# A change to a kernel

A Trainium2 kernel in raw Bass. Each change is traced through the code before it is run; then its result is given, and at the end why.

## The inputs

From the reference program:

~~~python
D_MODEL = 1024
BATCH = 1
SEQ = 256
DEPTH = 2
CHUNK = 64
N_MIXERS = 2
NORM_EPS = 1e-6
ATTN_HEADS = 16
ATTN_KV_HEADS = 4
ATTN_HEAD_DIM = 64
ATTN_GROUP = ATTN_HEADS // ATTN_KV_HEADS
ATTN_WINDOW = 128
WINDOW_CHUNKS = ATTN_WINDOW // CHUNK
ROPE_THETA = 10000.0
ATTN_IN_DIM = (ATTN_HEADS + 2 * ATTN_KV_HEADS) * ATTN_HEAD_DIM
HGRN_HEADS = 8
HGRN_KEY_DIM = D_MODEL // HGRN_HEADS
HGRN_VAL_DIM = D_MODEL // HGRN_HEADS
HGRN_IN_DIM = 4 * D_MODEL
PEER_HEADS = 8
PEER_N_KEYS = 128
PEER_N_EXPERTS = PEER_N_KEYS * PEER_N_KEYS
PEER_TOPK = 16
PEER_QUERY_DIM = 256
PEER_HALF = PEER_QUERY_DIM // 2
PEER_BLOCK = 128
N_ATTN_LAYERS = (DEPTH + N_MIXERS - 1) // N_MIXERS
N_HGRN_LAYERS = DEPTH // N_MIXERS
kernel_name = "hybrid_swa_hgrn2_peer_trunk"
_drawn_inputs = setup_inputs
def setup_inputs(seed: int = 0) -> dict:
    key = jax.random.key(seed)
    ks = jax.random.split(key, 16)
    f32 = jnp.float32
    nrm = lambda k, shape, scale: jax.random.normal(k, shape, f32) * scale
    return {
        'x': nrm(ks[0], (BATCH, SEQ, D_MODEL), 1.0),
        'mixer_norm': 1.0 + nrm(ks[1], (DEPTH, D_MODEL), 0.01),
        'attn_w_in': nrm(ks[2], (N_ATTN_LAYERS, D_MODEL, ATTN_IN_DIM), D_MODEL ** -0.5),
        'attn_sinks': nrm(ks[3], (N_ATTN_LAYERS, ATTN_HEADS), 0.5),
        'attn_w_out': nrm(ks[4], (N_ATTN_LAYERS, ATTN_HEADS * ATTN_HEAD_DIM, D_MODEL), (ATTN_HEADS * ATTN_HEAD_DIM) ** -0.5),
        'hgrn_w_in': nrm(ks[5], (N_HGRN_LAYERS, D_MODEL, HGRN_IN_DIM), D_MODEL ** -0.5),
        'hgrn_lb_raw': nrm(ks[6], (N_HGRN_LAYERS, HGRN_HEADS * HGRN_KEY_DIM), 0.5),
        'hgrn_out_norm': 1.0 + nrm(ks[7], (N_HGRN_LAYERS, HGRN_VAL_DIM), 0.01),
        'hgrn_w_out': nrm(ks[8], (N_HGRN_LAYERS, D_MODEL, D_MODEL), D_MODEL ** -0.5),
        'ffn_norm': 1.0 + nrm(ks[9], (DEPTH, D_MODEL), 0.01),
        'peer_w_q': nrm(ks[10], (DEPTH, D_MODEL, PEER_HEADS * PEER_QUERY_DIM), D_MODEL ** -0.5),
        'peer_sub_keys': nrm(ks[11], (DEPTH, PEER_HEADS, 2, PEER_N_KEYS, PEER_HALF), PEER_HALF ** -0.5),
        'peer_u': nrm(ks[12], (DEPTH, PEER_N_EXPERTS, D_MODEL), D_MODEL ** -0.5),
        'peer_v': nrm(ks[13], (DEPTH, PEER_N_EXPERTS, D_MODEL), D_MODEL ** -0.5),
        'final_norm': 1.0 + nrm(ks[14], (D_MODEL,), 0.01),
    }
def setup_inputs(seed=0):
    import zlib
    import numpy as np
    out = dict(_drawn_inputs(seed))
    spreads = {}
    factors = {'mixer_norm': 6.552,
     'attn_sinks': 8.0,
     'hgrn_out_norm': 42.442,
     'ffn_norm': 25.16,
     'peer_sub_keys': 2.669,
     'peer_u': 2.932,
     'final_norm': 33.047}
    for name, (base, spread) in spreads.items():
        noise = np.random.default_rng([zlib.crc32(name.encode()), seed]).standard_normal(out[name].shape)
        drawn = base * np.exp(spread * noise) if base else spread * noise
        out[name] = __import__('jax').numpy.asarray(drawn.astype(out[name].dtype))
    for name, factor in factors.items():
        out[name] = (out[name] * factor).astype(out[name].dtype)
    return out
~~~

## The kernel

This version passes the check below. Parts that the changes do not touch are left out, as marked.

~~~python
from contextlib import ExitStack
import numpy as np
import concourse.bass as bass
from concourse import mybir
F32 = mybir.dt.float32
U32 = mybir.dt.uint32
U8 = mybir.dt.uint8
ALU = mybir.AluOpType
ACT = mybir.ActivationFunctionType
AX = mybir.AxisListType.X
P = 128
TILES = 2
D = 1024
KT = D // P
EPS = 1e-6
HALF = 512
ITERS = 4
GQ, HD = 4, 64
QK = (GQ + 1) * HD
AW = (GQ + 2) * HD
AIN = KT * AW
# ... lines 22 to 25 left out
PH, KEYS, TOPK = 8, 128, 16
# ... lines 27 to 30 left out
RHC = RH * 2
RING = 8
# ... lines 33 to 59 left out
THIRD = (Pair(spread((20, 31)), 31, 32, spread((33, 38)) + (39, 42, 44, 46, 47), 43),
         Pair(spread((24, 30)), 30, 31, spread((32, 36)) + (37,) + spread((39, 43)) + (54,), 44),
         Pair(spread((11, 26)), 26, 27, tuple(range(28, 47, 2)), 41))
FOURTH = (Pair(spread((50, 66)), 66, 67, (68,) + spread((70, 73), (75, 80)) + (88,), 85),
# ... lines 64 to 70 stand in the diff
        self.engine, self.done, self.n = engine, done, 0
    def restart(self):
        self.engine.sem_clear(self.done)
        self.n = 0
# ... lines 75 to 82 left out
def bands(ap, n):
    return ap.rearrange("p (n w) -> p n w", n=n)
# ... lines 85 to 118 left out
def trunk(nc, x, cos, sin, masks_attn, masks_hgrn, ident_in, place_in, gains, mixer_gain, sinks, lb_raw, out_gain,
          attn_in, attn_out, hgrn_in, hgrn_out, route_w, experts, out):
    with ExitStack() as ctx:
# ... lines 122 to 125 left out
        def sem(name):
            return ctx.enter_context(nc.semaphore(name))
        ring = sb("ring", [P, RING * 2 * D])
        wmix = sb("wmix", [P, UNIT_HOMES + 1, 2 * D])
        wroute = sb("wroute", [P, ITERS, (KT + 1) * RHC * P])
        h = sb("h", [P, TILES, D])
        xn = sb("xn", [P, TILES, D])
        xTs = sb("xTs", [P, 2, KT, P])
# ... lines 134 to 147 left out
        ss = sb("ss", [P, 1])
# ... lines 149 to 152 left out
        rstd = sb("rstd", [P, 1])
        warm = sb("warm", [P, 2])
        rroute = sb("rroute", [P, TILES])
# ... lines 156 to 167 left out
        picks = sb("picks", [P, RHC, TOPK * TOPK])
        zeros = picks[:].rearrange("p c w -> p (c w)")
        grids = picks[:].bitcast(U32)
        cand, crest = picks[:, 0:RH, 0:PAIRS], picks[:, RH:RHC, 0:PAIRS]
# ... lines 172 to 182 left out
        def cut(room):
            at = [0]
            def part(words):
                at[0] += words
                assert at[0] <= room.shape[-1]
                return room[:, at[0] - words:at[0]]
            return part
        mix = sb("mix", [P, 3336])
        part = cut(mix)
        qkT_a = part(3 * P)
        vA = bands(part(ITERS * HD), ITERS)
        kA = bands(part(ITERS * CHUNK), ITERS)
        mx, mxs, nm, sink_d, sink_e, den, den_s, rden = (bands(part(2 * GQ), 2) for _ in range(8))
        cos_t, sin_t = bands(part(TILES * HD), TILES), bands(part(TILES * HD), TILES)
        amask = part(128 + 192)
        stash = bands(part(ITERS * AW), ITERS)
        part = cut(mix)
        hkq = part(4 * P)
        hk, hq = hkq[:, 0:2 * P], hkq[:, 2 * P:4 * P]
        sufpre = part(4 * P)
        suf, pre = sufpre[:, 0:2 * P], sufpre[:, 2 * P:4 * P]
        kq = bands(part(2 * 4 * P), 2)
        scT = part(2 * P)
        state = bands(part(ITERS * 2 * P), ITERS)
        hss = part(2)
# ... lines 208 to 221 stand in the diff
        pT = xTs[:, 0].rearrange("p k t -> p (k t)")
        prob = xn[:, 1].rearrange("p (g s) -> p g s", g=GQ)
        a_oT_slots, a_on_slots = prob[:, 0:2, CHUNK:CHUNK + P], prob[:, 2:4, CHUNK:CHUNK + P]
# ... lines 225 to 233 left out
        def a_oT(n):
            return a_oT_head if n < ITERS else a_oT_slots
        def in_fours(tile, k):
            return bands(xn[:, tile], HH)[:, :, k * P:(k + 1) * P]
# ... lines 238 to 253 left out
        acc = ps("acc", [P, D])
        y = ps("y", [P, D])
# ... lines 256 to 258 left out
        x0_in, x1_in, ident_sem = sem("x0_in"), sem("x1_in"), sem("ident_sem")
        rope_in, early_in, late_in = sem("rope_in"), sem("early_in"), sem("late_in")
        gain_in, gainT_in, gain_ready, gain_kept = sem("gain_in"), sem("gainT_in"), sem("gain_ready"), sem("gain_kept")
        wattn0_in = [sem(f"wattn0_in{g}") for g in range(ITERS)]
        wattn0_rest = sem("wattn0_rest")
        wout0_in = [sem(f"wout0_in{g}") for g in range(ITERS)]
        whgrn_in = [sem(f"whgrn_in{k}") for k in range(UNIT_PLACES)]
        whgrn_out_in = sem("whgrn_out_in")
        wroute_in = [sem(f"wroute_in{k}") for k in range(ITERS)]
        slot_in = [sem(f"slot_in{k}") for k in range(RING)]
# ... lines 269 to 275 stand in the diff
        half_rows, half_square, half_out = sem("half_rows"), sem("half_square"), sem("half_out")
        dots_ready, diag_ready, slots_free = sem("dots_ready"), sem("diag_ready"), sem("slots_free")
# ... lines 278 to 284 stand in the diff
        a_o, a_on_ready, a_oT_ps, a_oT_ready = sem("a_o"), sem("a_on_ready"), sem("a_oT_ps"), sem("a_oT_ready")
        a_outproj = sem("a_outproj")
        h_proj, h_act, h_gs, h_odd = sem("h_proj"), sem("h_act"), sem("h_gs"), sem("h_odd")
        h_factors, h_score = sem("h_factors"), sem("h_score")
        h_decayed, h_decayedT_ps, h_decayedT = sem("h_decayed"), sem("h_decayedT_ps"), sem("h_decayedT")
        h_o, h_sq, h_ims, h_rstd = sem("h_o"), sem("h_sq"), sem("h_ims"), sem("h_rstd")
        h_on_ready, h_oT_ps, h_oT_ready = sem("h_on_ready"), sem("h_oT_ps"), sem("h_oT_ready")
        h_outproj, unit_moved = sem("h_outproj"), sem("unit_moved")
        r_proj, r_qT, r_score, r_top = sem("r_proj"), sem("r_qT"), sem("r_score"), sem("r_top")
        r_done, r_gate, g_shift, g_exp = sem("r_done"), sem("r_gate"), sem("g_shift"), sem("g_exp")
        ROPE = ((cos_t, cos), (sin_t, sin))
        EARLY = ((amask, masks_attn), (sink_t[:], sinks.to_broadcast([P, 4 * GQ])))
# ... lines 297 to 303 stand in the diff
            if place < UNIT_HOMES:
                return wmix[:, place]
            if place == MOVED_PLACE:
                return wroute[:, 1, 0:2 * D]
# ... lines 308 to 316 stand in the diff
            return ring[:, k * 2 * D + D:(k + 1) * 2 * D]
        def own_tile(p):
            return p % 2
        def norm_at(p, tail):
            return 2 * p + 2 + tail
        def evacuations(p):
            return 2 * p + 1
        def banks0(g):
            return (ab[:, 0], ab[:, 1], cbank[:]) if g % 2 == 0 else (acc[:, 0:HALF], acc[:, HALF:D], rbank[:])
        def ahead_bank(g):
            return (acc[:, 0:HALF], acc[:, HALF:D], rbank[:], cbank[:])[g]
# ... lines 328 to 347 left out
        def _(sp):
            def load_unit(x):
                place, (j, half) = UNIT_PLACE[x], unit_part(x)
                tile, i = x // 16, x // 4 % ITERS
                if x < UNIT_HOMES:
                    sp.wait_ge(a_outproj, ITERS + 1 + x)
                elif place < UNIT_HOMES:
                    sp.wait_ge(h_proj, last_use_of_place(x) + 1)
                elif place == MOVED_PLACE:
                    sp.wait_ge(r_score, CHUNKS + 4)
                else:
                    sp.wait_ge(r_score, CHUNKS + (6 if place < UNIT_HOMES + 2 else 5))
                sp.dma_start(unit_weights(place), hgrn_in[heads_at(tile, i) * 2 + j][:, half * 2 * D:(half + 1) * 2 * D]).then_inc(whgrn_in[place], 16)
            def load_hgrn_out(tile, i):
                n = tile * ITERS + i
                if n > 0:
                    sp.wait_ge(h_outproj, n)
                else:
                    sp.wait_ge(a_outproj, 2 * ITERS)
                sp.dma_start(bands(wmix[:, UNIT_HOMES], HH), hgrn_out[heads_at(tile, i)]).then_inc(whgrn_out_in, 16)
            def load_route(layer, pair):
                if layer and pair == 0:
                    sp.wait_ge(r_score, CHUNKS + 3)
                elif layer and pair == 1:
# ... lines 372 to 381 stand in the diff
                for i in range(ITERS):
                    r = q - HEAD - HGRN_PERIOD * i
                    if r == 37 and i < ITERS - 1:
                        load_hgrn_out(tile, i + 1)
            sp.dma_start(h[:, 0], x[0]).then_inc(x0_in, 16)
            for to, of in ROPE:
                sp.dma_start(to, of).then_inc(rope_in, 16)
            half = AIN // 2
            sp.dma_start(win0(0)[:, 0:half], attn_in[0][:, 0:half]).then_inc(wattn0_in[0], 16)
            sp.dma_start(win0(0)[:, half:AIN], attn_in[0][:, half:AIN]).then_inc(wattn0_rest, 16)
            sp.wait_ge(x0_in, 16)
            sp.dma_start(win0(1), attn_in[1]).then_inc(wattn0_in[1], 16)
            sp.wait_ge(wattn0_rest, 16)
            sp.dma_start(win0(2), attn_in[2]).then_inc(wattn0_in[2], 16)
            sp.wait_ge(wattn0_in[1], 16)
            sp.dma_start(win0(3), attn_in[3]).then_inc(wattn0_in[3], 16)
            sp.dma_start(h[:, 1], x[1]).then_inc(x1_in, 16)
            sp.wait_ge(wattn0_in[2], 16)
            for g in range(ITERS):
# ... lines 401 to 415 stand in the diff
                    elif p == 2 and q == 15:
                        load_route(1, 3)
                    elif p == 2 and q == 36:
                        load_route(1, 2)
# ... lines 420 to 426 left out
                    if p == 3 and q == 5:
                        sp.wait_ge(norm_done, norm_at(3, 0) + 1)
                        sp.dma_start(out[0], xn[:, 0]).then_inc(out_done, 16)
            sp.wait_ge(norm_done, norm_at(3, 1) + 1)
            sp.dma_start(out[1][:, HALF:D], xn[:, 1, HALF:D]).then_inc(out_done, 16)
            sp.wait_ge(out_done, 16 * (TILES + 1))
        @block.gpsimd
        def _(pool):
# ... lines 435 to 437 left out
            pool.wait_ge(xT_ps, 4)
            pool.memset(prob[:, :, 0:CHUNK], 0.0).then_inc(cleared, 1)
            for n in range(PHASES * PER):
                q, k = n % PER, slot_of(n)
                if n == 0:
                    pool.wait_ge(first_eight_done, 1)
                elif n == TOPK // 2:
# ... lines 445 to 452 stand in the diff
                    pool.wait_ge(slots_free, tensor_rows(n - RING) + 1)
                late = n - PHASES * PER + 2
                if late < 0:
                    pool.indirect_dma_start(
                        out=ring[:, k * 2 * D:(k + 1) * 2 * D], out_offset=None, in_=experts,
# ... lines 458 to 468 left out
                ).then_inc(late_v[j], 16)
        @block.scalar
        def _(act):
# ... lines 472 to 479 stand in the diff
            def warm_table(k):
                act.wait_ge(warm_ready, 1)
                act.activation(warm[:, 1:2], warm[:, 0:1], ACT.Sqrt)
            def exps(n, w, source, to):
                g2 = n % 2
                act.wait_ge(a_nm, n + 1)
                for g in range(GQ):
                    act.activation(to(g), source(g), ACT.Exp, bias=nm[:, g2, g:g + 1], accum_out=den[:, g2, g:g + 1])
                act.activation(sink_e[:, g2], sink_d[:, g2], ACT.Exp).then_inc(a_exp, 1)
            def v0(g):
                act.wait_ge(a_proj, g + 1)
                copy(vA[:, g], banks0(g)[0][:, QK:AW]).then_inc(a_v, 1)
# ... lines 492 to 495 left out
            def exp0(g):
                side = sm[:, g % 2 * HALF:(g % 2 + 1) * HALF]
                exps(g, P, lambda c: bands(side, GQ)[:, c], lambda c: bands(side, GQ)[:, c])
            def pT0(g):
                act.wait_ge(a_pT_ps, g + 1)
                copy(pT_head[:, g % 2 * HALF:(g % 2 + 1) * HALF], banks0(g)[1]).then_inc(a_pT_act, 1)
            def oT0(g):
# ... lines 503 to 509 stand in the diff
                if r == 13:
                    act.wait_ge(a_qkT_ps, n + 1)
                    copy(qkT(n), ab[:, 1, 0:3 * P]).then_inc(a_qkT, 1)
# ... lines 513 to 520 left out
                elif r == 32:
                    act.wait_ge(a_oT_ps, n + 1)
                    copy(a_oT(n), bands(ab[:, 0, 256:512], 2)).then_inc(a_oT_ready, 1)
            def hgrn(tile, i, r):
                n = tile * ITERS + i
                if r == 14:
# ... lines 527 to 529 left out
                    act.activation(bands(xn[:, tile], HH)[:, :, 0:2 * P], ab[:, :, 0:2 * P], ACT.Tanh, scale=0.5)
# ... lines 531 to 537 left out
                elif r == 25 and tile == 0:
                    act.wait_ge(h_decayedT_ps, i + 1)
                    copy(k_decayedT(tile), bands(cbank[:, 0:2 * P], HH)).then_inc(h_decayedT, 1)
                elif r == 27:
                    act.wait_ge(h_o, n + 1)
                    for j in range(HH):
                        last = act.activation(h_on(tile)[:, j], cbank[:, 256 + j * P:256 + (j + 1) * P], ACT.Square, scale=0.5,
                                              accum_out=hss[:, j:j + 1])
# ... lines 546 to 551 left out
                elif r == 32:
                    act.wait_ge(h_oT_ps, n + 1)
                    copy(h_oT(tile), bands(cbank[:, 0:2 * P], HH), scale=ogain4[:]).then_inc(h_oT_ready, 1)
            def route_copy(u, c):
# ... lines 556 to 558 left out
                elif u % UNITS == 1:
                    copy(rqT[:, 2:4], bands(ab[:, 0], RHC)[:, 2:4]).then_inc(r_qT, 1)
                else:
                    copy(rqT[:], bands(rbank[:], RHC)).then_inc(r_qT, 1)
            def route_exp(u):
                hs, tile = heads_of(u), own_tile(u // UNITS)
                act.wait_ge(g_shift, u + 1)
                act.activation(ge[:, hs], cvs[:, hs], ACT.Exp, scale=rroute[:, tile:tile + 1]).then_inc(g_exp, 1)
# ... lines 567 to 582 left out
            def beside(p, q):
                tile = 1 - own_tile(p)
                if q == 2 and p:
                    act.wait_ge(h_ready, evacuations(p))
                    norm_squares(norm_at(p, 0), tile)
                elif q == 3 and p:
                    norm_sqrt(norm_at(p, 0), rstd[:])
                elif q == 6 and p == 3:
                    act.wait_ge(norm_done, norm_at(3, 0) + 1)
# ... lines 592 to 598 stand in the diff
                elif p == 0 and q == FIRST_HEAD_ONE[3] + 2:
                    route_exp(1)
                elif q == 85 and p == 0:
# ... lines 602 to 615 left out
                if p == 1 and FIRST_MOVE <= q < FIRST_MOVE + MOVES:
                    s = slice((q - FIRST_MOVE) * 2 * D // MOVES, (q - FIRST_MOVE + 1) * 2 * D // MOVES)
# ... lines 618 to 620 left out
                if q == MIXED + 2:
                    act.wait_ge(h_ready, evacuations(p) + 1)
                    norm_squares(norm_at(p, 1), tile)
                elif q == MIXED + 5:
                    norm_sqrt(norm_at(p, 1), rroute[:, tile:tile + 1])
# ... lines 626 to 637 left out
            for to, of in EARLY:
                act.dma_start(to, of).then_inc(early_in, 16)
            warm_table(0)
            act.wait_ge(x0_in, 16)
            norm_squares(0, 0)
            norm_sqrt(0, rstd[:])
# ... lines 644 to 661 left out
            pT0(3)
            act.wait_ge(x1_in, 16)
            norm_squares(1, 1)
# ... lines 665 to 671 stand in the diff
            stash_qkv(0)
            route_exp(0)
            stash_qkv(1)
# ... lines 675 to 681 left out
            act.activation(mix[:, 0:HALF], acc[:, 0:HALF], ACT.Square, accum_out=ss2[:, 0:1]).then_inc(half_square, 1)
            act.wait_ge(slots_free, tensor_rows(PHASES * PER))
            act.activation(mix[:, HALF:D], acc[:, HALF:D], ACT.Square, accum_out=ss2[:, 1:2]).then_inc(ss_ready, 1)
            norm_sqrt(norm_at(3, 1), rstd[:])
            act.wait_ge(rstd_ready, norm_at(3, 1) + 1)
            act.wait_ge(half_out, 1)
            link(copy(xn[:, 1, 0:HALF], xn[:, 1, 0:HALF], scale=rstd[:]))
            act.dma_start(out[1][:, 0:HALF], xn[:, 1, 0:HALF]).then_inc(out_done, 16)
        @block.vector
        def _(dve):
            link = InOrder(dve, dve_done)
            def norm_ims(k):
                dve.wait_ge(ss_ready, k + 1)
                link(dve.tensor_scalar(ms[:], ss[:], 1.0 / D, EPS, ALU.mult, ALU.add))
                dve.reciprocal(ims[:], ms[:]).then_inc(ims_ready, 1)
            def norm_scale(k, tile, by, sent):
# ... lines 698 to 703 stand in the diff
            def gained(k, side, row, half, source):
                dve.wait_ge(xT_ps, 2 * k + half + 1)
                ks = slice(4 * half, 4 * half + 4)
                dve.tensor_tensor(xTs[:, side, ks], source.rearrange("p (k t) -> p k t", k=4),
                                  gainT[:, row, ks].unsqueeze(2).broadcast_to([P, 4, P]), ALU.mult).then_inc(xT_mix if row < 2 else xT_route, 1)
            def add_up(tile, bank):
                dve.tensor_tensor(h[:, tile], h[:, tile], bank, ALU.add).then_inc(h_ready, 1)
            def rotate(n, tile, bank):
# ... lines 712 to 718 stand in the diff
                heads = [P, GQ + 1, HD // 2]
                c, sn = cos_t[:, tile].unsqueeze(1), sin_t[:, tile].unsqueeze(1)
                dve.tensor_tensor(bands(rot_c, GQ + 1), qk, c.broadcast_to([P, GQ + 1, HD]), ALU.mult)
                dve.tensor_tensor(bands(rot_s, GQ + 1)[:, :, 0:32], qk[:, :, 32:64], sn[:, :, 0:32].broadcast_to(heads), ALU.mult)
                link.mark(dve.tensor_tensor(bands(rot_s, GQ + 1)[:, :, 32:64], qk[:, :, 0:32], sn[:, :, 32:64].broadcast_to(heads), ALU.mult))
            def rotated(n):
                to, (rot_c, rot_s) = rqk(n), rot(n)
                link.hold()
                dve.tensor_tensor(to[:, 0:QK], rot_c, rot_s, ALU.add)
                dve.tensor_tensor(to[:, QK:QK + HD], rot_c[:, QK - HD:QK], rot_s[:, QK - HD:QK], ALU.add).then_inc(a_rope, 1)
            def shifts(n, i, source):
                g2 = n % 2
                sink = sink_t[:, i * GQ:(i + 1) * GQ]
# ... lines 732 to 734 left out
                dve.tensor_scalar(nm[:, g2], mxs[:, g2], -1.0, None, ALU.mult).then_inc(a_nm, 1)
# ... lines 736 to 740 left out
            def weigh(n, bank):
                dve.wait_ge(a_o, n + 1)
                dve.tensor_tensor(a_on(n).rearrange("p c (h d) -> p c h d", h=2), bank[:, 0:GQ * HD].rearrange("p (c h d) -> p c h d", c=2, h=2),
                                  rden[:, n % 2].rearrange("p (c h) -> p c h", c=2).unsqueeze(3).broadcast_to([P, 2, 2, HD]),
                                  ALU.mult).then_inc(a_on_ready, 1)
# ... lines 746 to 748 left out
            def mask0(g):
                dve.wait_ge(a_score, g + 1)
                side = bands(sm[:, g % 2 * HALF:(g % 2 + 1) * HALF], GQ)
                for half in range(2):
                    last = dve.scalar_tensor_tensor(side[:, half:GQ:2], bands(banks0(g)[2 - half][:, 0:2 * P], 2), HD ** -0.5,
                                                    amask[:, 0:128].unsqueeze(1).broadcast_to([P, 2, P]), ALU.mult, ALU.add)
                link(last)
                shifts(g, g, side)
            def attention(i, r):
# ... lines 758 to 763 left out
                elif r == 17:
                    dve.wait_ge(a_score, n + 1)
                    for half, bank in ((0, ab[:, 1]), (1, cbank[:])):
                        last = dve.scalar_tensor_tensor(
                            prob[:, half:GQ:2, 2 * P - w:2 * P], bands(bank[:, 0:2 * w], 2),
                            HD ** -0.5, amask[:, 128:320].unsqueeze(1).broadcast_to([P, 2, w]), ALU.mult, ALU.add)
# ... lines 770 to 775 left out
                elif r == 25:
                    dve.wait_ge(a_pT_ps, ITERS + 2 * i + 2)
                    dve.tensor_copy(pT[:, HALF:D], cbank[:]).then_inc(a_pT_dve, 1)
# ... lines 779 to 782 left out
            def produce(level):
                to = kq[:, level % 2]
                if level == 1:
                    dve.tensor_tensor(to[:, 2 * P:4 * P], hq, pre, ALU.mult).then_inc(h_factors, 1)
                else:
                    b = 1 << (level - 1)
                    dve.tensor_tensor(needed(to, b), needed(hkq, b), needed(sufpre, b), ALU.mult).then_inc(h_factors, 1)
# ... lines 790 to 803 left out
            def hgrn(tile, i, r):
                n = tile * ITERS + i
                if r == 15:
# ... lines 807 to 809 left out
                    dve.scalar_tensor_tensor(bands(hq, HH), tanh_q(tile), 1.0, ab[:, :, 0:P], ALU.add, ALU.mult).then_inc(h_factors, 1)
# ... lines 811 to 813 left out
                elif r == 16:
                    dve.scalar_tensor_tensor(gg(tile), gg(tile), 1.0, ab[:, :, 3 * P:4 * P], ALU.add, ALU.mult).then_inc(h_gs, 1)
# ... lines 816 to 820 left out
                elif r == 23:
                    link(consume(tile, i, 6))
                    if tile == 0:
                        dve.tensor_tensor(k_decayed(tile), bands(hk, HH), bands(suf, HH), ALU.mult).then_inc(h_decayed, 1)
                    else:
                        dve.tensor_tensor(kq[:, 0, 2 * P:4 * P], hq, pre, ALU.mult).then_inc(h_factors, 1)
# ... lines 827 to 832 left out
                elif r == 30:
# ... lines 834 to 836 left out
                    dve.tensor_tensor(h_on(tile), h_on(tile), gg(tile), ALU.mult).then_inc(h_on_ready, 1)
# ... lines 838 to 920 left out
            def compare(u):
                places(heads_of(u), slice(0, TOPK))
                cs, to, shape = grid_of(u)
                link.mark(dve.tensor_tensor(to, sid[:, cs].unsqueeze(2).broadcast_to(shape),
                                            cab[:, heads_of(u)].rearrange("p h c k -> p (h c) k").unsqueeze(3).broadcast_to(shape), ALU.bitwise_xor))
            def choose(u):
                hs = heads_of(u)
                p, count = u // UNITS, hs.stop - hs.start
                _, to, _ = grid_of(u)
# ... lines 930 to 938 left out
            def gates(u):
# ... lines 940 to 945 left out
                dve.tensor_tensor(gate[:, here].rearrange("p (h k) -> p h k", k=TOPK), ge[:, hs],
                                  ginv[:, hs].unsqueeze(2).broadcast_to([P, count, TOPK]), ALU.mult).then_inc(r_gate, count)
# ... lines 948 to 962 left out
            def later_eight():
# ... lines 964 to 970 left out
                link(dve.scalar_tensor_tensor(expert[:, 0, some], chosen[:, 0, 0, some], float(KEYS), chosen[:, 0, 1, some], ALU.mult, ALU.add))
# ... lines 972 to 986 left out
            def foreground(n):
                tile, k = own_tile(n // PER), slot_of(n)
                dve.wait_ge(slot_in[k], 16 * (n // RING + 1))
                dve.tensor_tensor_reduce(out=u_rows(k), in0=u_rows(k), in1=xn[:, tile], scale=1.0, scalar=0.0,
                                         op0=ALU.mult, op1=ALU.add, accum_out=dots[:, n % TOPK:n % TOPK + 1]).then_inc(dots_ready, 1)
                if n and vector_row(n - 1):
                    add_row(n - 1)
            def add_row(n):
# ... lines 995 to 997 left out
                dve.scalar_tensor_tensor(h[:, tile], v_rows(k), coef[:, c:c + 1], h[:, tile], ALU.mult, ALU.add).then_inc(v_added, 1)
            def beside(p, q):
# ... lines 1000 to 1002 left out
                    if vector_rows(p * PER):
                        dve.wait_ge(v_added, vector_rows(p * PER))
                    add_up(tile, acc[:])
# ... lines 1006 to 1012 stand in the diff
                    gained(norm_at(p, 0), 0, 1, q - 6, ab[:, q - 6])
                if p == 0 and q in FIRST_HEAD_ONE:
                    route_head(1, FIRST_HEAD_ONE.index(q))
                if p == 0 and q == 84:
                    dve.tensor_tensor(lbp[:], lbr[:], lbr[:], ALU.subtract).then_inc(lb_zero, 1)
                elif p == 0 and q == 87:
                    dve.wait_ge(lb_exp, 1)
                    link(dve.reciprocal(lbp[:], lbe[:]))
                    link(dve.tensor_tensor(lbe[:], lbe[:], lbp[:], ALU.mult))
                    link(dve.tensor_tensor(lb[:], lbe[:], lbe[:], ALU.subtract))
                    dve.tensor_scalar(half_lb[:], lb[:], -0.5, 0.5, ALU.mult, ALU.add)
                    dve.tensor_scalar(ogain4[:], ogain[:], 0.25, None, ALU.mult)
                    dve.tensor_scalar(mid_lb[:], lb[:], 0.5, 0.5, ALU.mult, ALU.add).then_inc(lb_ready, 1)
                for unit in range(2, UNITS):
                    if q in pair_plan(p, unit).dve:
                        route_pair(p * UNITS + unit, pair_plan(p, unit).dve.index(q))
# ... lines 1029 to 1035 left out
                if q == MIXED:
                    if p == 0:
                        dve.wait_ge(a_outproj, 2 * ITERS)
# ... lines 1039 to 1043 left out
                        link(dve.memset(scT, 0.0))
                elif q == MIXED + 2:
                    gained(norm_at(p, 1), 1, 2 + (p + 1) // 2, 0, ab[:, 0])
                    gained(norm_at(p, 1), 1, 2 + (p + 1) // 2, 1, ab[:, 1])
# ... lines 1048 to 1054 stand in the diff
            norm_ims(0)
            norm_plain(0, 0)
            dve.wait_ge(gainT_in, 16)
            gained(0, 0, 0, 0, ab[:, 0])
# ... lines 1059 to 1081 left out
            dve.wait_ge(a_outproj, ITERS)
            dve.tensor_tensor(h[:, 0, HALF:D], h[:, 0, HALF:D], y[:, HALF:D], ALU.add).then_inc(h_ready, 1)
# ... lines 1084 to 1086 left out
            gained(1, 0, 0, 0, acc[:, 0:HALF])
            gained(1, 0, 0, 1, acc[:, HALF:D])
            dve.wait_ge(late_in, 16 * len(LATE))
# ... lines 1090 to 1096 stand in the diff
            first_eight(0)
            second_eight(0)
            later_eight()
# ... lines 1100 to 1107 left out
            link(dve.tensor_scalar(ms2[:, 0:1], ss2[:, 0:1], 1.0 / D, EPS, ALU.mult, ALU.add))
            dve.tensor_tensor(xn[:, 1, 0:HALF], acc[:, 0:HALF], mix[:, D:D + HALF], ALU.mult).then_inc(half_out, 1)
            dve.wait_ge(ss_ready, norm_at(3, 1) + 1)
            link(dve.scalar_tensor_tensor(ms2[:, 1:2], ss2[:, 1:2], 1.0 / D, ms2[:, 0:1], ALU.mult, ALU.add))
            dve.reciprocal(ims[:], ms2[:, 1:2]).then_inc(ims_ready, 1)
            dve.wait_ge(rstd_ready, norm_at(3, 1) + 1)
            dve.scalar_tensor_tensor(xn[:, 1, HALF:D], acc[:, HALF:D], rstd[:], mix[:, D + HALF:2 * D], ALU.mult, ALU.mult).then_inc(norm_done, 1)
        @block.tensor
        def _(pe):
            def transposes(of, half, to):
                for c in range(4):
                    at_ = (half * 4 + c) * P
                    last = nc.tensor.transpose(to[:, c * P:(c + 1) * P], of[:, at_:at_ + P], ident[:])
                last.then_inc(xT_ps, 1)
            def project_qkv(to, side, w, ks):
                for k in ks:
                    last = nc.tensor.matmul(to[:, 0:AW], xTs[:, side, k], w[:, k * AW:(k + 1) * AW], start=k == 0, stop=k == KT - 1)
                if ks[-1] == KT - 1:
                    last.then_inc(a_proj, 1)
# ... lines 1127 to 1131 left out
            def project_out(n, c, j, w):
                last = nc.tensor.matmul(y[:, j * HALF:(j + 1) * HALF], a_oT(n)[:, c],
                                        w[:, c * D + j * HALF:c * D + (j + 1) * HALF], start=n % ITERS == 0 and c == 0, stop=True,
                                        skip_group_check=True)
                if c == 1 and j == 1:
                    last.then_inc(a_outproj, 1)
                elif c == 1 and n == ITERS - 1:
                    last.then_inc(y_half, 1)
            def p0(g, part_):
# ... lines 1141 to 1143 left out
                elif part_ == 0:
                    pe.wait_ge(wattn0_in[g], 16)
                    if g >= 2:
# ... lines 1147 to 1160 stand in the diff
                transpose_qk(g, banks0(g)[1])
            def s0(g):
                pe.wait_ge(a_qkT, g + 1)
                if g >= 2:
                    pe.wait_ge(a_oT_ready, g - 1)
                for c in range(GQ):
                    rows = slice(c % 2 * HD, c % 2 * HD + HD)
# ... lines 1168 to 1170 left out
            def pt0(g):
                pe.wait_ge(a_exp, g + 1)
                side = sm[:, g % 2 * HALF:(g % 2 + 1) * HALF]
                for c in range(GQ):
                    last = nc.tensor.transpose(banks0(g)[1][:, c * P:(c + 1) * P], side[:, c * P:(c + 1) * P], ident[:])
                last.then_inc(a_pT_ps, 1)
            def o0(g):
                pe.wait_ge(a_pT_act, g + 1)
                for c in range(GQ):
                    last = nc.tensor.matmul(banks0(g)[2][:, c * HD:(c + 1) * HD], pT_head[:, g % 2 * HALF + c * P:g % 2 * HALF + (c + 1) * P], vA[:, g],
# ... lines 1181 to 1192 left out
            def attention(i, r):
# ... lines 1194 to 1197 left out
                elif r in (15, 16):
                    pe.wait_ge(a_qkT, n + 1)
                    if i == 0:
                        pe.wait_ge(a_stash, ITERS)
                    for g in range(2 * (r - 15), 2 * (r - 15) + 2):
                        bank = (ab[:, 1], cbank)[g % 2]
                        rows = slice(g % 2 * HD, g % 2 * HD + HD)
# ... lines 1205 to 1210 left out
                elif r in (22, 23):
                    pe.wait_ge(a_exp, n + 1)
                    bank = (ab[:, 1], cbank)[r - 22]
                    for g in range(2 * (r - 22), 2 * (r - 22) + 2):
                        for b in range(2):
                            to = (g % 2 * 2 + b) * P
                            last = nc.tensor.transpose(bank[:, to:to + P], prob[:, g, b * P:(b + 1) * P], ident[:])
                    last.then_inc(a_pT_ps, 1)
                elif r in (27, 28):
                    pe.wait_ge(a_pT_act, n + 1)
                    pe.wait_ge(a_pT_dve, i + 1)
                    for g in range(2 * (r - 27), 2 * (r - 27) + 2):
                        to = ab[:, 0, g * HD:(g + 1) * HD]
# ... lines 1224 to 1233 left out
            def project(n, r):
# ... lines 1235 to 1240 left out
                for u in range(2):
# ... lines 1242 to 1245 left out
                    for c in range(3):
                        for k in range(KT // 2):
                            step, cost = cost * 7 // 32, cost + 1 + c // 2
# ... lines 1249 to 1273 left out
            def hgrn(tile, i, r):
# ... lines 1275 to 1284 left out
                elif r == 26:
# ... lines 1286 to 1292 left out
                    for j in range(HH):
                        own = slice(j * P, (j + 1) * P)
                        to = cbank[:, 256 + j * P:256 + (j + 1) * P]
# ... lines 1296 to 1319 left out
            def broadcast_gain(row):
                for k in range(KT):
                    last = nc.tensor.matmul(y[:, k * P:(k + 1) * P], ident[0:HD, row * KT + k:row * KT + k + 1].broadcast_to([HD, P]),
                                            gain_rows[:], start=True, stop=True, skip_group_check=True)
                last.then_inc(gain_ready, 1)
            def route_project(u, c, ks):
                if ks[0] == 0 and opens_chunk(u, c):
                    route_begin(u, c)
                for k in ks:
                    last = nc.tensor.matmul(bank_of(u, c), weights_of(u)[:, (k * RHC + c) * P:(k * RHC + c + 1) * P], xTs[:, 1, k],
                                            start=k == 0, stop=k == KT - 1)
                if ks[-1] == KT - 1 and closes_chunk(u, c):
                    last.then_inc(r_proj, 1)
            def route_begin(u, c):
# ... lines 1334 to 1340 left out
                elif unit >= 2:
                    pe.wait_ge(wroute_in[pair_of(u)], 16 * (p // 2 + 1))
                    pe.wait_ge(r_top, chunk_of(u, 0))
                    if u == 2:
                        pe.wait_ge(a_stash, 3)
            def route_scores(u, cs):
                pe.wait_ge(r_qT, chunk_of(u, cs[0]) + 1)
                for c in cs:
                    last = nc.tensor.matmul(bank_of(u, c), rqT[:, c], weights_of(u)[:, (KT * RHC + c) * P:(KT * RHC + c + 1) * P], start=True, stop=True)
                last.then_inc(r_score, 1)
            def pair_projects(p, unit, q):
                slots = pair_plan(p, unit).pe
                if q in slots:
                    s, n = slots.index(q), len(slots)
                    first, end = s * RHC * KT // n, (s + 1) * RHC * KT // n
                    for c in range(first // KT, (end - 1) // KT + 1):
                        route_project(p * UNITS + unit, c, range(max(first - c * KT, 0), min(end - c * KT, KT)))
            def foreground(n):
# ... lines 1359 to 1362 left out
                if n == 0:
                    pe.wait_ge(a_stash, 2)
# ... lines 1365 to 1379 left out
            def beside(p, q):
                tile = 1 - own_tile(p)
                if p == 0 and q in (1, 2):
# ... lines 1383 to 1391 stand in the diff
                    if q in (5, 6):
                        transposes(xn[:, tile], q - 5, ab[:, q - 5])
                    elif q == HEAD:
# ... lines 1395 to 1400 left out
                if p == 3:
                    if q == 2:
                        broadcast_gain(2)
                    return
                for i in range(ITERS):
                    if p == 0:
                        attention(i, q - ATTN_HEAD - ATTN_PERIOD * i)
                    else:
# ... lines 1409 to 1414 stand in the diff
                    transposes(h[:, tile], 0, ab[:, 0])
                    transposes(h[:, tile], 1, ab[:, 1])
                elif q == MIXED + 3:
                    route_project(u, 0, range(KT))
                elif q == MIXED + 4:
                    route_project(u, 1, range(KT))
# ... lines 1421 to 1424 left out
                elif q in (MIXED + 7, MIXED + 8):
                    route_project(u + 1, q - MIXED - 5, range(KT))
# ... lines 1427 to 1434 left out
            pe.wait_ge(norm_done, 1)
            transposes(xn[:, 0], 0, ab[:, 0])
            transposes(xn[:, 0], 1, ab[:, 1])
# ... lines 1438 to 1469 left out
            pe.wait_ge(norm_done, 2)
            transposes(xn[:, 1], 0, acc[:, 0:HALF])
            transposes(xn[:, 1], 1, acc[:, HALF:D])
# ... lines 1473 to 1477 left out
            for half in range(2):
                pe.wait_ge(xT_route, half + 1)
                for c in range(2):
# ... lines 1481 to 1490 stand in the diff
                        foreground(p * PER + q - 1)
                    beside(p, q)
            foreground(PHASES * PER - 1)
def shape_constants():
    pos = np.arange(TILES * P, dtype=np.float32)[:, None]
    freq = np.float32(10000.0) ** (-np.arange(0, HD, 2, dtype=np.float32) / np.float32(HD))
    angle = (pos * freq[None]).astype(np.float32)
    c, s = np.cos(angle), np.sin(angle)
    cos = np.concatenate([c, c], 1).reshape(TILES, P, HD).transpose(1, 0, 2)
    sin = np.concatenate([-s, s], 1).reshape(TILES, P, HD).transpose(1, 0, 2)
# ... lines 1501 to 1515 left out
def lay_out(a):
# ... lines 1517 to 1522 left out
    attn_out = a["attn_w_out"][0].reshape(4, 2, P, D).transpose(0, 2, 1, 3).reshape(4, P, 2 * D)
    w = a["hgrn_w_in"][0].reshape(KT, P, 4, 8, P)
    hgrn_in = w.transpose(3, 1, 0, 2, 4).reshape(8, P, KT * HALF)
    hgrn_out = a["hgrn_w_out"][0].reshape(4, HH, P, D).transpose(0, 2, 1, 3)
    wq = a["peer_w_q"].reshape(2, KT, P, ITERS, RHC, P).transpose(0, 3, 2, 1, 4, 5).reshape(2 * ITERS, P, -1)
    keys = a["peer_sub_keys"].reshape(2, ITERS, RHC, KEYS, P).transpose(0, 1, 4, 2, 3).reshape(2 * ITERS, P, -1)
    return {
        "x": a["x"].reshape(TILES, P, D),
        "mixer_gain": np.concatenate([a["mixer_norm"], a["ffn_norm"]]).reshape(4, KT, P).transpose(2, 0, 1),
        "gains": np.concatenate([a["ffn_norm"].reshape(-1, P), a["final_norm"].reshape(-1, P), np.zeros((HD - 3 * KT, P), np.float32)]),
# ... lines 1533 to 1535 left out
        "experts": np.concatenate([a["peer_u"], a["peer_v"]], 2).reshape(2 * EXPERTS, 2 * D),
    }
_ORDER = ["x", "cos", "sin", "masks_attn", "masks_hgrn", "ident_in", "place_in", "gains", "mixer_gain", "sinks", "lb_raw", "out_gain",
          "attn_in", "attn_out", "hgrn_in", "hgrn_out", "route_w", "experts"]
def kernel(**inputs):
# ... lines 1541 to 1546 left out
    args.append(nc.dram_tensor("out", (TILES, P, D), F32, kind="ExternalOutput").ap())
    trunk(nc, *args)
    r = run_bass_kernel_spmd(nc, [arrays], core_ids=[0])
    return r.results[0]["out"].reshape(1, TILES * P, D)
~~~

## The check

Each version is built for the chip and then run in the instruction-level simulator with its race detector on. The run must end, and the outputs must be finite and agree with the reference within bounds. A version can fail by a data race, a semaphore race, a deadlock, NaN or inf, wrong values, a read of memory that it has not written, or a refusal by the build. The simulator fills memory that was never written with NaN and refuses most reads of bytes that still belong to an earlier tile. The race detector takes semaphore waits and drains, with what follows from them, as order. Queue order serves between TensorE's matmuls and transposes, except in the row-tile case below; on another engine it does not order a compute instruction's write after an earlier compute instruction's read, whatever the distance. It also counts as data races, when nothing orders them, two engines on one PSUM bank and 32-partition quadrant, reads included; two matmuls from different row tiles of one tiling mode into one bank and quadrant; and two Pool instructions in which different Q7 cores both read or both write the same 16 partitions, the cores being counted from each operand's start partition. A wait on an engine's compute instruction covers its earlier compute instructions. Most reads of SBUF or PSUM bytes last written under another tensor's name are refused, padding included.

## Change 1, to the kernel above

~~~diff
--- before.py
+++ after.py
@@ -64,7 +64,9 @@
           Pair(spread((45, 57)), 57, 58, spread((59, 63)) + (74, 75, 77) + spread((79, 82)), 78),
           Pair(spread((36, 52)), 52, 53, tuple(range(54, 73, 2)), 67))
 FIRST_HEAD_ONE = spread((3, 9)) + (10,)
-LAST_AHEAD = (3, 4, 5, 6)
+LAST_STASH = 1
+AHEAD_PIECES = ((0, 6), (6, 11), (11, 16), (16, 22), (22, 27), (27, 32))
+GROUP_AHEAD = (2, 3, 5, 6)
 HEAD_DVE = {0: tuple(range(111, 118)), 1: (118, 119, 120, 122, 123, 125, 126)}
 class InOrder:
     def __init__(self, engine, done):
@@ -208,14 +210,14 @@
         hms = part(2)
         him = part(2)
         hrs = part(2)
-        part = cut(wroute[:, ITERS - 1])
+        part = cut(ring[:, ITERS * AIN:RING * 2 * D])
         sm = part(2 * HALF)
         rot_head = part(2 * QK)
         rqk_head = bands(part(2 * 3 * P), 2)
         pT_head = part(2 * HALF)
         a_on_head = bands(part(GQ * HD), 2)
-        a_oT_head = bands(part(GQ * HD), 2)
         qkT_b = part(3 * P)
+        a_oT_head = bands(picks[:, 0], 2)
         part = cut(xTs[:, 0].rearrange("p k t -> p (k t)"))
         rot_slots = part(2 * QK)
         rqk_slots = part(3 * P)
@@ -269,7 +271,7 @@
         out_done = sem("out_done")
         dve_done, act_done = sem("dve_done"), sem("act_done")
         h_ready, ss_ready, ims_ready, rstd_ready = sem("h_ready"), sem("ss_ready"), sem("ims_ready"), sem("rstd_ready")
-        norm_done = sem("norm_done")
+        norm_done, gain0_in = sem("norm_done"), sem("gain0_in")
         xT_ps, xT_route, xT_mix = sem("xT_ps"), sem("xT_route"), sem("xT_mix")
         lb_zero, lb_exp, lb_ready = sem("lb_zero"), sem("lb_exp"), sem("lb_ready")
         zeros_ready, cleared, warm_ready = sem("zeros_ready"), sem("cleared"), sem("warm_ready")
@@ -278,7 +280,7 @@
         coef_ready, v_added = sem("coef_ready"), sem("v_added")
         y_half, h_half, first_eight_done = sem("y_half"), sem("h_half"), sem("first_eight_done")
         late_v = [sem("late_v0"), sem("late_v1")]
-        a_stash = sem("a_stash")
+        a_stash, a_ahead = sem("a_stash"), sem("a_ahead")
         a_proj, a_v, a_rope, a_qkT_ps, a_qkT = sem("a_proj"), sem("a_v"), sem("a_rope"), sem("a_qkT_ps"), sem("a_qkT")
         a_score, a_nm, a_exp = sem("a_score"), sem("a_nm"), sem("a_exp")
         a_pT_ps, a_pT_act, a_pT_dve = sem("a_pT_ps"), sem("a_pT_act"), sem("a_pT_dve")
@@ -297,7 +299,7 @@
         LATE = ((lbr[:], lb_raw), (place[:].rearrange("p c a -> p (c a)"), place_in.to_broadcast([P, 2 * TOPK])), (hmask[:], masks_hgrn),
                 (ogain[:], out_gain))
         def win0(g):
-            return ring[:, g * AIN:(g + 1) * AIN] if g < ITERS - 1 else wroute[:, 2, 0:AIN]
+            return ring[:, g * AIN:(g + 1) * AIN]
         def wout0(g):
             return wmix[:, g]
         def unit_weights(place):
@@ -308,9 +310,7 @@
             pair, at_ = ITERS - 1 - (place - UNIT_HOMES) // 2, (place - UNIT_HOMES) % 2
             return wroute[:, pair, at_ * 2 * D:(at_ + 1) * 2 * D]
         def slot_of(n):
-            return (n + 5) % RING
-        def ring_groups(k):
-            return (1, 2, 2, 3, 3)[k]
+            return (n + 6) % RING
         def u_rows(k):
             return ring[:, k * 2 * D:k * 2 * D + D]
         def v_rows(k):
@@ -372,10 +372,6 @@
                     sp.wait_ge(unit_moved, MOVES)
                 elif layer:
                     sp.wait_ge(h_proj, 18 if pair == 3 else 22)
-                elif pair == ITERS - 1:
-                    sp.wait_ge(a_outproj, ITERS)
-                elif pair == 2:
-                    sp.wait_ge(a_proj, 2 * ITERS)
                 sp.dma_start(wroute[:, pair], route_w[layer * ITERS + pair]).then_inc(wroute_in[pair], 16)
             def hgrn_loads(p, q):
                 tile = 1 - own_tile(p)
@@ -401,15 +397,16 @@
                 sp.dma_start(wout0(g), attn_out[g]).then_inc(wout0_in[g], 16)
             load_route(0, 0)
             sp.dma_start(gain_rows[:], gains).then_inc(gain_in, 16)
+            sp.wait_ge(xT_ps, 2)
+            sp.dma_start(xn[:, 0], gains[0:KT].rearrange("(o k) t -> o (k t)", o=1).to_broadcast([P, D])).then_inc(gain0_in, 16)
             for to, of in LATE:
                 sp.dma_start(to, of).then_inc(late_in, 16)
             load_route(0, 1)
             load_route(0, 3)
+            load_route(0, 2)
             for p in range(PHASES):
                 for q in range(PER):
-                    if p == 0 and q == LAST_AHEAD[-1] + 1:
-                        load_route(0, 2)
-                    elif p == 1 and q == 4:
+                    if p == 1 and q == 4:
                         load_route(1, 0)
                     elif p == 1 and q == 104:
                         load_route(1, 1)
@@ -445,8 +442,8 @@
                     pool.wait_ge(r_done, 1)
                 elif n % TOPK == 0:
                     pool.wait_ge(r_done, n // TOPK + 1)
-                if n < RING and k < 5:
-                    pool.wait_ge(a_proj, ITERS + ring_groups(k))
+                if n < RING and k < len(AHEAD_PIECES):
+                    pool.wait_ge(a_ahead, k + 1)
                 if n >= RING and vector_row(n - RING):
                     pool.wait_ge(v_added, vector_rows(n - RING) + 1)
                 elif n >= RING:
@@ -472,8 +469,8 @@
             link = InOrder(act, act_done)
             def copy(to, of, scale=1.0):
                 return act.activation(to, of, ACT.Copy, scale=scale)
-            def norm_squares(k, tile):
-                act.activation(xn[:, tile], h[:, tile], ACT.Square, accum_out=ss[:]).then_inc(ss_ready, 1)
+            def norm_squares(k, tile, to=None):
+                act.activation(xn[:, tile] if to is None else to, h[:, tile], ACT.Square, accum_out=ss[:]).then_inc(ss_ready, 1)
             def norm_sqrt(k, to):
                 act.wait_ge(ims_ready, k + 1)
                 act.activation(to, ims[:], ACT.Sqrt).then_inc(rstd_ready, 1)
@@ -503,7 +500,7 @@
                 act.wait_ge(a_oT_ps, g + 1)
                 copy(a_oT(g), bands(banks0(g)[2][:, 256:512], 2)).then_inc(a_oT_ready, 1)
             def stash_qkv(g):
-                act.wait_ge(a_proj, ITERS + g + 1)
+                act.wait_ge(a_ahead, GROUP_AHEAD[g])
                 copy(stash[:, g], ahead_bank(g)[:, 0:AW]).then_inc(a_stash, 1)
             def attention(i, r):
                 n = ITERS + i
@@ -592,7 +589,7 @@
                     copy(mix[:, D:2 * D], y[:]).then_inc(gain_kept, 1)
                 elif p == 0 and q == 0:
                     stash_qkv(2)
-                elif p == 0 and q == LAST_AHEAD[-1] + 1:
+                elif p == 0 and q == LAST_STASH:
                     stash_qkv(3)
                 elif p == 0 and q == 2:
                     route_copy(1, 2)
@@ -665,7 +662,7 @@
             norm_sqrt(1, rstd[:])
             oT0(3)
             act.wait_ge(h_ready, 1)
-            norm_squares(2, 0)
+            norm_squares(2, 0, y[:])
             norm_sqrt(2, rroute[:, 0:1])
             route_copy(0, 0)
             route_copy(0, 1)
@@ -698,6 +695,10 @@
                 dve.wait_ge(gain_ready, sent)
                 dve.wait_ge(rstd_ready, k + 1)
                 dve.scalar_tensor_tensor(xn[:, tile], h[:, tile], by, y[:], ALU.mult, ALU.mult).then_inc(norm_done, 1)
+            def norm_scale_in_place(k, tile, by):
+                dve.wait_ge(gain0_in, 16)
+                dve.wait_ge(rstd_ready, k + 1)
+                dve.scalar_tensor_tensor(xn[:, tile], h[:, tile], by, xn[:, tile], ALU.mult, ALU.mult).then_inc(norm_done, 1)
             def norm_plain(k, tile):
                 dve.wait_ge(rstd_ready, k + 1)
                 dve.tensor_scalar(xn[:, tile], h[:, tile], rstd[:], None, ALU.mult).then_inc(norm_done, 1)
@@ -712,7 +713,7 @@
                 if tile == 0:
                     dve.wait_ge(a_v, n + 1)
                 else:
-                    dve.wait_ge(a_proj, 2 * ITERS)
+                    dve.wait_ge(a_ahead, len(AHEAD_PIECES))
                     dve.wait_ge(a_stash, n - ITERS + 1)
                 rot_c, rot_s = rot(n)
                 qk = bands(bank[:, 0:QK], GQ + 1)
@@ -1006,7 +1007,7 @@
                 elif q == 3 and p:
                     norm_ims(norm_at(p, 0))
                 elif q == 4 and p == 3:
-                    norm_scale(norm_at(p, 0), tile, rstd[:], 5)
+                    norm_scale(norm_at(p, 0), tile, rstd[:], 4)
                 elif q == 4 and p:
                     norm_plain(norm_at(p, 0), tile)
                 elif q in (6, 7) and p in (1, 2):
@@ -1048,7 +1049,7 @@
                 elif q == MIXED + 4:
                     norm_ims(norm_at(p, 1))
                 elif q == MIXED + 5:
-                    norm_scale(norm_at(p, 1), tile, rroute[:, tile:tile + 1], p + 2)
+                    norm_scale(norm_at(p, 1), tile, rroute[:, tile:tile + 1], p + 1)
                 for unit in range(2):
                     if q in HEAD_DVE[unit]:
                         route_head((p + 1) * UNITS + unit, HEAD_DVE[unit].index(q))
@@ -1090,7 +1091,7 @@
             top_half(0)
             link(top_half(1))
             best_eight()
-            norm_scale(2, 0, rroute[:, 0:1], 1)
+            norm_scale_in_place(2, 0, rroute[:, 0:1])
             top_other_half(0)
             top_other_half(1)
             candidates(0)
@@ -1147,14 +1148,16 @@
                         pe.wait_ge(a_v, g - 1)
                         pe.wait_ge(a_rope, g - 1)
                 project_qkv(banks0(g)[0], 0, win0(g), range(part_ * 4, part_ * 4 + 4))
-            def ahead(g, ks):
-                if ks[0] == 0:
-                    if g == 0:
+            def ahead(piece):
+                for step in range(*AHEAD_PIECES[piece]):
+                    g, k = step // KT, step % KT
+                    if step == 0:
                         pe.wait_ge(xT_mix, 4)
                         pe.wait_ge(a_rope, ITERS)
-                    elif g >= 2:
+                    elif g >= 2 and k == 0:
                         pe.wait_ge(r_top, g - 1)
-                project_qkv(ahead_bank(g), 0, win0(g), ks)
+                    last = nc.tensor.matmul(ahead_bank(g)[:, 0:AW], xTs[:, 0, k], win0(g)[:, k * AW:(k + 1) * AW], start=k == 0, stop=k == KT - 1)
+                last.then_inc(a_ahead, 1)
             def t0(g):
                 if g >= 2:
                     pe.wait_ge(a_pT_act, g - 1)
@@ -1383,9 +1386,6 @@
                     route_project(1, q + 1, range(KT))
                 elif p == 0 and q == 3:
                     route_scores(1, (2, 3))
-                if p == 0 and q in LAST_AHEAD:
-                    s, n = LAST_AHEAD.index(q), KT // len(LAST_AHEAD)
-                    ahead(ITERS - 1, range(s * n, (s + 1) * n))
                 if p in (1, 2):
                     if q == 5:
                         pe.wait_ge(norm_done, norm_at(p, 0) + 1)
@@ -1409,6 +1409,8 @@
                         hgrn(tile, i, q - HEAD - HGRN_PERIOD * i)
                 u = (p + 1) * UNITS
                 if q == MIXED + 2:
+                    if p == 0:
+                        pe.wait_ge(gain_in, 16)
                     broadcast_gain((p + 1) // 2)
                 if q == MIXED + 1:
                     pe.wait_ge(h_ready, evacuations(p) + 1)
@@ -1481,10 +1483,8 @@
                     route_project(0, c, range(4 * half, 4 * half + 4))
             route_scores(0, (0,))
             route_scores(0, (1,))
-            pe.wait_ge(gain_in, 16)
-            broadcast_gain(0)
-            for g in range(ITERS - 1):
-                ahead(g, range(KT))
+            for piece in range(len(AHEAD_PIECES)):
+                ahead(piece)
             for p in range(PHASES):
                 for q in range(PER):
                     if p or q:
~~~

### Trace

1. The hunks in order:
- Constants: LAST_AHEAD is replaced by LAST_STASH, AHEAD_PIECES and GROUP_AHEAD.
- Head scratch moves from wroute[3] to `ring[:, ITERS * AIN:RING * 2 * D]`, and a_oT_head moves to `picks[:, 0]`.
- Semaphores gain0_in and a_ahead are new.
- win0(3) moves from wroute[2] into ring; slot_of uses +6; ring_groups is gone.
- load_route drops two waits; SP loads a broadcast gain into xn[:,0]; load_route(0,2) comes earlier.
- Pool waits on a_ahead.
- ACT: norm_squares(2) writes y; stash_qkv waits on a_ahead; stash_qkv(3) moves to q 1.
- DVE: norm_scale_in_place is new; rotate's wait changes; gain_ready counts drop by one.
- PE: ahead runs in pieces, all before the loop; the first broadcast_gain goes; a gain_in wait appears at p 0, MIXED+2.

2. Space in ring. It has 8 x 2048 = 16384 words. AIN = 8 x 384 = 3072, so win0(0..3) cover 0 to 12288 and the room is 4096 words. The parts are sm 1024, rot_head 640, rqk_head 768, pT_head 1024, a_on_head 256 and qkT_b 384. The running sums are 1024, 1664, 2432, 3456, 3712, 4096, so `assert at[0] <= room.shape[-1]` holds exactly. a_oT_head needs 256 words, and `picks[:, 0]` has TOPK*TOPK = 256, banded as [P,2,128] as before.

3. Do gathers overwrite weights still being read? Matmul `step` reads ring words step*384 to step*384+384. The first piece ends at step 6, word 2304, and slot 0 ends at 2048. The following ends are 11 to 4224 (slot 1: 4096), 16 to 6144 (6144), 22 to 8448 (8192), 27 to 10368 (10240) and 32 to 12288 (12288). Gather n=2 has k=0 and waits for a_ahead 1; n=7 has k=5 and waits for 6. Matmuls start and complete in program order according to the Trainium skill's TensorE page, so each count covers the earlier reads, p0's reads included.

4. Gathers n=0 and n=1 take slots 6 and 7, which are the scratch. They have k ≥ 6 and no a_ahead wait, only `pool.wait_ge(first_eight_done, 1)` (n=1 follows it on Pool). DVE calls best_eight(), which raises it, after `dve.wait_ge(a_outproj, ITERS)`. The fourth output projection consumes the fourth a_oT, so PE's reads of pT_head, sm and qkT_b and ACT's exponents and copies lie behind it. Would qkT_b be used later, in phase 0 attention? The function qkT is left out; however, those bytes were formerly reloaded by load_route(0,3) after a_outproj 4, and the reload was consumed as route weights, so such a use would already have collided. Scratch is free there.

5. GROUP_AHEAD. Groups finish at steps 8, 16, 24 and 32; pieces 2, 3, 5 and 6 end at 11, 16, 27 and 32. Each stash therefore reads a finished group. When a_ahead is 2, PE may be writing group 1 in acc's second bank while ACT reads the first; the banks differ. At a_ahead 5, PE writes cbank while ACT reads rbank; again different.

6. Start flags and bank reuse: `start=k == 0` falls on steps 0, 8, 16 and 24, each in its own bank. A piece boundary inside a group (step 6, 11, 22, 27) does not restart it. Group 2 waits for r_top 1 and group 3 for r_top 2, as before. Moving group 3 earlier puts its write to cbank ahead of beside(0, 1..3), but r_top 2 is still the release wait. Nothing printed uses cbank between that write and stash_qkv(3); attention waits for a_stash ITERS.

7. Can PE block on r_top 2 for ever? If its increments lie after norm_scale_in_place, DVE first needs gain0_in and rstd_ready 3. gain0_in needs SP, whose new wait is xT_ps 2, met by PE's first two transposes. rstd_ready 3 needs ACT norm_sqrt(2), ahead of the stashes. The old `gain_ready` dependency on PE is gone. No loop forms.

8. xn[:,0] under the new DMA. Its earlier accesses are ACT's Square, norm_plain and the transposes. `sp.wait_ge(xT_ps, 2)` follows both transposes, and they follow norm_done 1. ACT's old junk write there for norm 2 would have collided, but it now goes to y. DVE waits for gain0_in 16 before reading. gains rows 0 to 7 are ffn_norm[0] in k, t order, which is also what broadcast_gain(0) selected. The source is one contiguous row repeated over partitions; a repeated source is allowed. Output and in1 coincide element for element, and norm_done still increments.

9. ACT's write to y. Is PE or DVE still there? `act.wait_ge(h_ready, 1)` follows DVE's add of y[:, HALF:D], which follows a_outproj 4; the first half's add is older on DVE. The next printed PE writer of y is project_out for tile 1; its a_oT comes from ACT's later copy through a_oT_ready, covering the Square. Could unit 0's routing bank be y? bank_of is left out, but route_scores writes that same bank, and formerly broadcast_gain(0) followed it immediately with no r_top wait, so y cannot be it. ACT may write fp32 to PSUM. One instruction spans two banks; the Trainium skill does not say that ACT is limited to one. The next projection starts with start=True in each half, so the junk does not accumulate.

10. picks[:,0] as a_oT_head. `zeros` views the same buffer. ACT's first copy waits for a_oT_ps, covering PE reads issued before it. Whether PE reads zeros later, as filler among the head groups, lies in omitted lines and is not guessed. candidates(0) writes cand only after DVE's a_outproj 4, so the projection reads are finished.

11. Route loads. wroute[3] no longer holds scratch and wroute[2] no longer holds win0(3), so the two removed waits protected nothing that remains. Each wroute_in still gets 16 per layer, matching `16 * (p // 2 + 1)`.

12. gain_ready counts: broadcasts at p 0, 1, 2 give 1, 2, 3, matching p + 1; broadcast_gain(2) gives 4, matching the p 3 wait. gain_rows is first read at p 0, MIXED+2, behind `pe.wait_ge(gain_in, 16)`.

13. a_proj now stops at 4. The three printed kinds of wait above 4 (stash, rotate, Pool) are all changed, and load_route's is removed. rotate's a_ahead 6 still covers PE's reads of xTs[:,0] before rot_slots overwrites them. On ACT, stash_qkv(3) at q 1 is caught by no earlier printed branch, and q 2 keeps route_copy(1, 2).

14. Weighing: no fault follows from the printed lines. The riskiest new access is gather n=0 over the head scratch, closed by first_eight_done after a_outproj 4. Next comes ACT's Square into y, closed by h_ready 1. The remaining doubt is omitted use of zeros or a_proj. The forecast is a pass.

Verdict before the run: it passes the check (chance of passing: 80 in 100).

### Result

The version passed the check. It also gave the right result on a Trainium2 chip.

## Why change 1 passed

A near version failed with a data race:

~~~text
RaceCondition: Single-core race (core 0)
WRITE(xn) without proper synchronization with prior op READ(xn) which is PE instruction #5, but this WRITE is only synchronized with PE instructions through #0. The current op is SDMA packets on HWDGE queue of SP (qSPDynamicHW) engines 0,1,2,3,4,5,6,7,8,9,10,11,12,13,14,15 (#15 on engine 0).
Prior Instruction I-9535 :  PE Matmult wait:S[norm_done]>=1 out=[dt.float32@ab_set:[[1024, 128], [1, 128]]] in=[dt.float32@ident_set:[[128, 128], [1, 128]], dt.float32@xn_set:[[2048, 128], [1, 128]]] start_tensor_calc=True stop_tensor_calc=True is_transpose=True tile_size=(128, 128) tile_position=(0, 0) 
[cut]
~~~

From that version to this one:

~~~diff
--- before.py
+++ after.py
@@ -398,5 +398,5 @@
             load_route(0, 0)
             sp.dma_start(gain_rows[:], gains).then_inc(gain_in, 16)
-            sp.wait_ge(ss_ready, 1)
+            sp.wait_ge(xT_ps, 2)
             sp.dma_start(xn[:, 0], gains[0:KT].rearrange("(o k) t -> o (k t)", o=1).to_broadcast([P, D])).then_inc(gain0_in, 16)
             for to, of in LATE:
~~~

The tightest spot is the early load of the gain row into `xn[:, 0]`. Those bytes still hold the first norm's output, which PE reads in `transposes(xn[:, 0], 0, ab[:, 0])` and `transposes(xn[:, 0], 1, ab[:, 1])`.

SP waits with `sp.wait_ge(xT_ps, 2)`. Each half's last transpose increments `xT_ps`, so the count 2 comes after all eight. The PE stream waits for `norm_done` 1 first, so the count also follows `norm_plain(0, 0)` and, through it, ACT's Square.

The near version waited for `ss_ready` 1, which ACT's Square alone raises, before those later accesses. Its message names the pair: the SP queue's write of xn against PE instruction #5, a Matmult with `is_transpose=True` waiting `S[norm_done]>=1`, while the write was ordered only through PE #0.

The other end holds too. The junk square of norm 2, tile 0's second, goes to `y[:]`, and DVE waits `gain0_in` 16 before reading the row.

The rule: a DMA may overwrite a buffer that another engine's compute reads only behind a wait that covers its last reader. The message shows this; the Trainium skill's TensorE page adds that matmuls finish in program order, so one increment on the last covers the earlier ones. The near version on a chip: not run.

The trace in hindsight. Step 8 decided it: it lists Square, norm_plain and the transposes as the earlier accesses of `xn[:, 0]` and closes them with `xT_ps` 2, the line the near version lacked. The recounts hold: scratch 4096 words, piece ends 2304 to 12288, `gain_ready` 1 to 4.

Steps 4, 9 and 10 rest partly on left-out lines: `qkT`, `bank_of`, and later use of `zeros`. The pass settles these doubts for the simulator, along with possible left-out `a_proj` waits. The right result on the chip supports, without proving in general, that ACT may write both banks of `y` in one instruction. Step 14 ranked the gather over the head scratch and the Square into y as riskiest and did not name the `xn[:, 0]` load.

To carry over. When a DMA is moved early into a buffer reused as scratch, list every earlier access of those bytes and check that its wait comes from the last reader's completion, not from an earlier stage of the same chain.
